# A change to a kernel

A Trainium2 kernel in raw Bass. Each change is traced through the code before it is run; then its result is given, and at the end why.

## The inputs

From the reference program:

~~~python
D_MODEL = 1024
BATCH = 1
SEQ = 512
DEPTH = 1
PLE_DIM = 256
D_FF = 2816
EPS = 1e-6
MLA_HEADS = 8
MLA_Q_RANK = 256
MLA_KV_RANK = 256
MLA_NOPE = 64
MLA_ROPE = 32
MLA_V = 64
ROPE_THETA = 10000.0
Q_BLOCK = 128
ML_HEADS = 4
ML_QK = 64
ML_V = 128
ML_CHUNK = 128
CONV_W = 5
N_DIR = 2
MLA_OUT = MLA_HEADS * MLA_V
ML_OUT = ML_HEADS * ML_V
IN_SPLITS = (MLA_Q_RANK, MLA_KV_RANK, MLA_ROPE, ML_HEADS * ML_QK, ML_HEADS * ML_QK, ML_OUT,
             N_DIR * ML_HEADS, N_DIR * ML_HEADS, ML_OUT, 2 * D_MODEL)
IN_WIDTH = sum(IN_SPLITS)
kernel_name = 'hybrid_mla_mlstm_macaron_encoder'
~~~

The reference program's inputs, by name, type and shape:

~~~text
x: float32 [1, 512, 1024]
p: float32 [1, 1, 512, 256]
positions: int32 [1, 512]
ffn1_pre_norm: float32 [1, 1024]
ffn1_post_norm: float32 [1, 1024]
ffn1_w_gate: float32 [1, 1024, 2816]
ffn1_w_up: float32 [1, 1024, 2816]
ffn1_w_down: float32 [1, 2816, 1024]
mix_pre_norm: float32 [1, 1024]
mix_post_norm: float32 [1, 1024]
w_in: float32 [1, 1024, 4144]
mla_q_norm: float32 [1, 256]
mla_kv_norm: float32 [1, 256]
mla_w_uq: float32 [1, 256, 768]
mla_w_uk: float32 [1, 256, 512]
mla_w_uv: float32 [1, 256, 512]
ml_conv_w: float32 [1, 5, 512]
ml_conv_b: float32 [1, 512]
ml_i_bias: float32 [1, 2, 4]
ml_f_bias: float32 [1, 2, 4]
ml_head_norm: float32 [1, 512]
w_branch_mla: float32 [1, 512, 1024]
w_branch_ml: float32 [1, 512, 1024]
w_out: float32 [1, 1024, 1024]
ffn2_pre_norm: float32 [1, 1024]
ffn2_post_norm: float32 [1, 1024]
ffn2_w_gate: float32 [1, 1024, 2816]
ffn2_w_up: float32 [1, 1024, 2816]
ffn2_w_down: float32 [1, 2816, 1024]
ple_pre_norm: float32 [1, 1024]
ple_post_norm: float32 [1, 1024]
ple_w_proj: float32 [1, 256, 1024]
ple_w_gate: float32 [1, 1024, 1024]
~~~

## The kernel

This version passes the check below. Parts that the changes do not touch are left out, as marked.

~~~python
from contextlib import ExitStack
import numpy as np
import concourse.bass as bass
from concourse import mybir
ALU = mybir.AluOpType
ACT = mybir.ActivationFunctionType
AX = mybir.AxisListType
F32 = mybir.dt.float32
F32R = mybir.dt.float32r
I32 = mybir.dt.int32
P = 128
S = 512
D = 1024
KD = D // P
TB = S // P
F = 2816
KF = F // P
PLE = 256
EPS = 1e-6
# ... lines 20 to 25 left out
RING = 4
CH = 1024
# ... lines 28 to 30 left out
C_MV = C_MK + MLH * MLQK
C_I = C_MV + MLH * MLV
C_F = C_I + 2 * MLH
# ... lines 34 to 40 stand in the diff
MQK = SPC + 1
UQ = MQK + 4
UK = UQ + 2
# ... lines 44 to 51 left out
EPA = WO + 8
UP2 = EPA + 1
DN2 = UP2 + UPN
# ... lines 55 to 66 left out
YBANK = [4, 5, 6, 7, 0, 1, 2, 3]
# ... lines 68 to 71 left out
E_CHUNK, E_BANKS = {2: EPA, 3: EPB}, [5, 6, 7, 3]
E_SPLIT = {2: (0, 3, 14, 24), 3: (0, 0, 12, 24)}
def loaded_totals():
# ... lines 75 to 80 stand in the diff
LOADED = loaded_totals()
def program(nc, w, const, out):
    ctx = ExitStack()
    with ctx:
        block_build(nc, w, const, out, ctx)
def block_build(nc, w, const, out, ctx):
# ... lines 87 to 99 left out
    v_hi = sb("v_hi", [P, KD, S], F32R)
    v_lo = sb("v_lo", [P, KD, S], F32R)
    w_raw = sb("w_raw", [P, RING, CH])
    w_hi = sb("w_hi", [P, RING, CH], F32R)
    w_lo = sb("w_lo", [P, RING, CH], F32R)
    r_b = sb("r_b", [P, S])
    sqacc = sb("sqacc", [P, S])
    scratch = sb("scratch", [P, 4, S])
    A0 = cursor[0]
    KB = 1024
    assert A0 % 2048 == 0
    ident = at("ident", [P, P], F32, A0 + 97 * KB)
# ... lines 112 to 119 stand in the diff
    vec_rows = ar("vec_rows", [P, P], 20)
    pos_i = ar("pos_i", [P, S], 94, I32)
# ... lines 122 to 159 left out
    B = [ctx.enter_context(nc.psum_tensor(f"bank{i}", [P, S], F32)) for i in range(8)]
    used = [0]
    def scol(n):
        a = used[0]
        used[0] += n
        assert used[0] <= 288
        return small[:, a:a + n]
    nw = [scol(16) for _ in range(4)]
    r1c = scol(4)
# ... lines 169 to 172 left out
    nb = scol(4)
    sums = scol(32)
    rsum = scol(4)
    halfpost = scol(16)
    decb = scol(16)
    den = scol(8)
    hsq = scol(16)
    hrs = scol(16)
    ifb = scol(2)
    sel = scol(2)
# ... lines 183 to 188 stand in the diff
    w_hi_done, w_lo_done, w_used = sem("w_hi_done"), sem("w_lo_done"), sem("w_used")
    consts_in, p_in = sem("consts_in"), sem("p_in")
    CONSTS = 16 * (len(VEC_ROWS) + 1)
    pool_step, dve_step, act_step = sem("pool_step"), sem("dve_step"), sem("act_step")
    pool_made, vecs_T, cols_ready = sem("pool_made"), sem("vecs_T"), sem("cols_ready")
    gains_in = sem("gains_in")
    X_PARTS = [(0, 2), (2, 4), (4, 6), (6, 8)]
    x_in = [sem(f"x_in{i}") for i in range(len(X_PARTS))]
    w0_second, w_hi_half, w_lo_half = sem("w0_second"), sem("w_hi_half"), sem("w_lo_half")
    ang_ready, cs_ready = sem("ang_ready"), sem("cs_ready")
    out_stored = sem("out_stored")
    m_out, Mb_in = sem("m_out"), [sem(f"Mb_in{d}") for d in range(2)]
    e_dram = nc.dram_tensor("e_rows", (P, 4, S), F32, kind="Internal").ap()
    m_dram = nc.dram_tensor("m_rows", (2, MLH, S), F32, kind="Internal").ap()
    class Signals(dict):
        def __init__(self, prefix):
            super().__init__()
            self.prefix = prefix
        def __missing__(self, name):
            self[name] = sem(f"{self.prefix}_{name}")
            return self[name]
    class Boundary:
        signals = Signals("boundary")
        PER = {"y_ready": (8, 7, 1, 7, 0), "y_copied": (0, 8, 8, 8, 0), "ysq_act": (0, 8, 8, 8, 8),
# ... lines 213 to 216 left out
        def __init__(self, n):
            self.n = n
        def __getitem__(self, name):
            return self.signals[name]
        def wait(self, eng, name, value):
            eng.wait_ge(self.signals[name], sum(self.PER[name][:self.n]) + value)
    bs = [Boundary(n) for n in range(5)]
    def three(o, ws, a_hi, a_lo, start, stop):
        whi, wlo = ws
        nc.tensor.matmul(o, whi, a_hi, start=start, stop=False)
        nc.tensor.matmul(o, whi, a_lo, start=False, stop=False)
        return nc.tensor.matmul(o, wlo, a_hi, start=False, stop=stop)
    def three_tm(o, ws, a_hi, a_lo, start, stop):
        whi, wlo = ws
        nc.tensor.matmul(o, a_hi, whi, start=start, stop=False)
        nc.tensor.matmul(o, a_hi, wlo, start=False, stop=False)
        return nc.tensor.matmul(o, a_lo, whi, start=False, stop=stop)
# ... lines 234 to 252 stand in the diff
        c = slice(512 * a, 512 * a + 512)
        sp.dma_start(w_raw[:, 0, c].rearrange("p (k c) -> p k c", k=2),
                     w["ffn1_w_gate"][0, 256 * a:256 * a + 256, 0:256].rearrange("(k p) c -> p k c", p=P)
                     ).then_inc(w_loaded[0] if a == 0 else w0_second, 16)
    def half_hi(act, n, a):
        c = slice(512 * a, 512 * a + 512)
        act.wait_ge(w_loaded[n], 16)
        if n == 0 and a == 1:
            act.wait_ge(w0_second, 16)
        nc.scalar.activation(w_hi[:, n, c], w_raw[:, n, c], ACT.Copy).then_inc(w_hi_half if a == 0 else w_hi_done, 1)
        hi_next[0] = n + a
    def half_lo(dve, n, a):
        c = slice(512 * a, 512 * a + 512)
        dve.wait_ge(w_hi_half if a == 0 else w_hi_done, n + 1)
        nc.vector.tensor_tensor(w_lo[:, n, c], w_raw[:, n, c], w_hi[:, n, c].bitcast(F32),
                                ALU.subtract).then_inc(w_lo_half if a == 0 else w_lo_done, 1)
        lo_next[0] = n + a
    hi_next, lo_next = [0], [0]
    def hi_upto(act, n):
        while hi_next[0] <= min(n, CHUNKS - 1):
            split_hi(act, hi_next[0])
            hi_next[0] += 1
    def lo_upto(dve, n):
        while lo_next[0] <= min(n, CHUNKS - 1):
            split_lo(dve, lo_next[0])
            lo_next[0] += 1
    def act_after(act, n):
        hi_upto(act, n + 3)
        act.wait_ge(w_used, n + 1)
    def dve_after(dve, n):
        lo_upto(dve, n + 3)
        dve.wait_ge(w_used, n + 1)
    dn, an, pn = [0], [0], [0]
    def dlink(dve, ins):
        dn[0] += 1
        ins.then_inc(dve_step, 1)
        dve.wait_ge(dve_step, dn[0])
# ... lines 290 to 292 left out
        act.wait_ge(act_step, an[0])
    def plink(pool, ins):
# ... lines 295 to 303 stand in the diff
        for k in range(3):
            dlink(dve, nc.vector.scalar_tensor_tensor(t, y, -0.5, y, ALU.mult, ALU.mult))
            dlink(dve, nc.vector.tensor_tensor(u, t, x, ALU.mult))
            last = nc.vector.scalar_tensor_tensor(dst if k == 2 else y, u, 1.5, y, ALU.add, ALU.mult)
            if k < 2:
                dlink(dve, last)
        return last
    def root_act(act, n):
        bs[n].wait(act, "r1_ready", 1)
# ... lines 313 to 321 stand in the diff
        dlink(dve, nc.vector.tensor_tensor(u, t, x, ALU.mult))
        return nc.vector.scalar_tensor_tensor(dst, u, 1.5, y, ALU.add, ALU.mult)
    def col(name, m):
        c = VEC[name] + m
        return cols[:, c:c + 1]
    def bcast_rows(o, c):
        for tb in range(TB):
            last = nc.tensor.matmul(o[:, tb * P:(tb + 1) * P], c[:, tb:tb + 1].broadcast_to([P, P]), ident[:],
# ... lines 330 to 336 left out
    def y_squares_pool(pool, n, p):
        b = bs[n]
        b.wait(pool, "ysq_act", p + 1)
        if p == 0:
            nc.gpsimd.tensor_copy(sqacc[:], scratch[:, 0, :]).then_inc(b["y_acc"], 1)
# ... lines 342 to 344 left out
    def y_sum(pe, n, p, first=False, last=False):
        b = bs[n]
        if p < ADDED[n]:
            b.wait(pe, "y_acc", ADDED[n])
            src = sqacc[:]
        else:
            b.wait(pe, "ysq_act", p + 1)
            src = scratch[:, p % 4, :]
# ... lines 353 to 360 left out
    def boundary_pe(pe, n):
# ... lines 362 to 366 left out
        y_sum(pe, n, 7, last=True)
# ... lines 368 to 372 left out
        b.wait(pe, "r1_ready", 2 if n == 1 else 1)
        b.wait(pe, "y_copied", KD)
        bcast_rows(B[R1_BANK], r1c).then_inc(b["r1b_ready"], 1)
# ... lines 376 to 379 left out
    def y_copy_dve(dve, n, p, ready):
        ready(dve, p)
        bs[n].wait(dve, "ysq_act", p + 1)
        nc.vector.tensor_copy(ys[:, p, :], ybank(p)).then_inc(bs[n]["y_copied"], 1)
    def y_square_act(act, n, p, ready):
        b = bs[n]
# ... lines 386 to 388 left out
        nc.scalar.activation(scratch[:, p % 4, :], ybank(p), ACT.Square).then_inc(b["ysq_act"], 1)
    def post_norm_dve(dve, n):
# ... lines 391 to 399 stand in the diff
    def h_tile_psum_dve(dve, n, m, post):
        b = bs[n]
# ... lines 402 to 406 left out
        nc.vector.scalar_tensor_tensor(h_bank(m), ys[:, m, :], post(m), B[R1_BANK][:], ALU.mult,
                                       ALU.mult).then_inc(b["t_ready"], 1)
        b.wait(dve, "t_ready", m + 1)
        nc.vector.tensor_tensor(h_bank(m), h_bank(m), h[:, m, :], ALU.add).then_inc(b["h_ready"], 1)
    def v_lo_psum_dve(dve, n, m, pre):
        b = bs[n]
        b.wait(dve, "h_kept", m + 1)
        nc.vector.scalar_tensor_tensor(v_lo[:, m, :], h_bank(m), pre(m), v_hi[:, m, :].bitcast(F32),
                                       ALU.mult, ALU.subtract).then_inc(b["v_ready"], 1)
    def boundary_dve(dve, n, post, pre, N):
# ... lines 417 to 419 left out
        bs[n].wait(dve, "r1b_ready", 1)
# ... lines 421 to 429 left out
    def v_tiles_psum_act(act, n, pre, N=None):
        b = bs[n]
        for m in range(KD):
            if n >= 2 and m == 2:
                hi_upto(act, N + 3)
            b.wait(act, "h_ready", m + 1)
            nc.scalar.activation(v_hi[:, m, :], h_bank(m), ACT.Copy, scale=pre(m)).then_inc(b["vhi_ready"], 1)
            nc.scalar.activation(h[:, m, :], h_bank(m), ACT.Copy).then_inc(b["h_kept"], 1)
            if n >= 2 and m == 0:
                e_act(act, n, 3)
            if m >= 4:
# ... lines 441 to 447 stand in the diff
            if m == 0:
                nc.gpsimd.tensor_copy(sqacc[:], scratch[:, 0, :]).then_inc(b["h_acc"], 1)
# ... lines 450 to 455 stand in the diff
            for j in js:
                if n == 0 and j < 2 and k == 0:
                    pe.wait_ge(w_lo_half, j + 1)
                elif k % 4 == (2 if n == 0 and j < 2 else 0):
                    pe.wait_ge(w_lo_done, N + j + 1)
            b.wait(pe, "vhi_ready", k + 1)
            for j in js:
                for f in range(2):
                    c = (k % 4) * 256 + f * P
                    o, (whi, wlo) = B[4 + 2 * (j % 2) + f], wv(N + j, c, c + P)
# ... lines 466 to 468 left out
            for j in js:
# ... lines 470 to 473 left out
                if k % 4 == 3:
                    last.then_inc(w_used, 1)
# ... lines 476 to 499 left out
        b.wait(pe, "h_acc", KD)
# ... lines 501 to 507 left out
    def lead_dve(dve, n, N):
        b = bs[n]
# ... lines 510 to 532 stand in the diff
            for j in range(loaded, 4):
                if N + j >= RING:
                    sp.wait_ge(w_lo_done, N + j - RING + 1)
# ... lines 536 to 593 stand in the diff
                        if k == tail[0]:
# ... lines 595 to 682 stand in the diff
        return lambda m: col(name, m)
    def ybank(p):
        return B[YBANK[p]][:]
    ms = Signals("mix")
    w_in = w["w_in"]
    def sp_chunk(sp, n, pieces):
        if n >= RING:
            sp.wait_ge(w_lo_done, n - RING + 1)
        for dst, src in pieces:
            sp.dma_start(dst, src).then_inc(w_loaded[n % RING], 16)
# ... lines 693 to 700 left out
    def mixer_sp(sp):
# ... lines 702 to 737 left out
        for j in range(8):
            g, half = (j % 2, j // 2) if j < 4 else (j // 2, j % 2)
# ... lines 740 to 748 left out
    def e_stored_act(act):
# ... lines 750 to 756 left out
        for kk in range(4):
# ... lines 758 to 781 left out
    def mixer_pe(pe):
# ... lines 783 to 868 left out
        for s in range(STEPS + 4):
            if s < STEPS:
                scores(s)
            if s >= 4:
# ... lines 873 to 875 left out
                c, kk = (s - 4) // 4, s % 4
# ... lines 877 to 942 left out
        for u in range(8):
# ... lines 944 to 952 left out
            first, final = u < 2, u >= 6
# ... lines 954 to 1000 left out
        for j in range(8):
            g, half = (j % 2, j // 2) if j < 4 else (j // 2, j % 2)
# ... lines 1003 to 1022 left out
    def conv_tap(dve, i):
# ... lines 1024 to 1026 left out
        src = conv_in[:, ct, j:j + S]
# ... lines 1028 to 1038 left out
    def mixer_dve(dve):
# ... lines 1040 to 1064 left out
        t0, t1 = scratch[:, 0, :], scratch[:, 1, :]
# ... lines 1066 to 1278 left out
    def mixer_act(act):
# ... lines 1280 to 1349 left out
        for d in range(2):
            act.wait_ge(ms["RQ_T"], d + 1)
            src = B[2 + d][:].rearrange("p (c q r) -> p c q r", c=4, q=4)
# ... lines 1353 to 1358 left out
        for d in range(2):
            for par in range(2):
                r = slice(64 * par, 64 * par + 64)
                src = B[3][r, 32 * d:32 * d + 32].rearrange("p (c r) -> p c r", c=4)[:, :, 4 * d + par:4 * d + par + 3:2]
# ... lines 1363 to 1464 left out
    def e_products_pe(pe, n, stretch):
# ... lines 1466 to 1469 left out
        for i in range(E_SPLIT[n][stretch], E_SPLIT[n][stretch + 1]):
            q, k, part = i // 6, i // 3 % 2, i % 3
            c = k * 512 + q * P
            whi, wlo = wv(chunk, c, c + P)
# ... lines 1474 to 1640 left out
    def vec_src(name):
        src = w[name][0]
        return src.rearrange("j (m p) -> (j m) p", p=P) if name == "ml_conv_w" else src.rearrange("(m p) -> m p", p=P)
    @block.sync
    def _(sp):
# ... lines 1646 to 1666 left out
        for j in range(8):
            half, g = (j // 2, j % 2) if j < 4 else (j % 2, j // 2)
            if j == 4:
                sp.wait_ge(p_in, 80)
                sp.wait_ge(w_used, DN2 + KF)
                sp.dma_start(e_sb[:, 0:4, :], e_dram).then_inc(p_in, 16)
            cols4(sp, PG + j, w["ple_w_gate"], half, 256 * g)
        for a in range(2):
            for tb in range(TB):
                sp.wait_ge(ps["o_out"], 4 * a + tb + 1)
                c = slice(512 * a, 512 * a + 512)
# ... lines 1678 to 1680 left out
    def _(pool):
        nc.gpsimd.memset(sqacc[:, 0:P], 1.0).then_inc(pool_made, 1)
        nc.gpsimd.memset(ones[:], 1.0).then_inc(pool_made, 1)
# ... lines 1684 to 1690 stand in the diff
        bs[1].wait(pool, "y_sum", 1)
        plink(pool, nc.gpsimd.memset(maskbig[:], 0.0))
        for d in range(2):
            sgn = 1 if d == 0 else -1
            nc.gpsimd.affine_select(out=maskbig[:, d, :], in_=maskbig[:, d, :], compare_op=ALU.is_ge, fill=BIG, base=0,
                                    pattern=[[sgn, P]], channel_multiplier=-sgn).then_inc(pool_made, 1)
# ... lines 1697 to 1703 stand in the diff
        gate_pool(pool)
    @block.vector
    def _(dve):
        b = bs[0]
        def x_tile(m):
            b.wait(dve, "vhi_ready", m + 1)
            nc.vector.scalar_tensor_tensor(v_lo[:, m, :], B[XBANK[m]][:], col("ffn1_pre_norm", m),
                                           v_hi[:, m, :].bitcast(F32), ALU.mult, ALU.subtract).then_inc(b["v_ready"], 1)
# ... lines 1712 to 1750 left out
        f1[2](dve, rope_angles, nope_ones)
        for p in range(KD):
            y_copy_dve(dve, 1, p, f1[4])
        boundary_dve(dve, 1, half_post(0), gain("mix_pre_norm"), CQ)
        mixer_dve(dve)
        for p in range(KD):
            if p == 4:
# ... lines 1758 to 1764 stand in the diff
        gate_dve(dve)
    @block.scalar
    def _(act):
        act.dma_start(vec_rows[0:8, :], vec_src("ffn1_pre_norm")).then_inc(gains_in, 16)
        act.wait_ge(pool_made, 2)
        nc.scalar.activation(sums[:, 0:1], ones[:, 0:1], ACT.Square)
        b = bs[0]
        def x_hi(m):
            b.wait(act, "y_ready", m + 1)
            nc.scalar.activation(v_hi[:, m, :], B[XBANK[m]][:], ACT.Copy, scale=col("ffn1_pre_norm", m)).then_inc(b["vhi_ready"], 1)
        def x_square(m):
            b.wait(act, "h_ready", m + 1)
            if m >= 4:
                b.wait(act, "h_acc", m - 3)
            nc.scalar.activation(scratch[:, m % 4, :], h[:, m, :], ACT.Square).then_inc(b["hsq_ready"], 1)
# ... lines 1780 to 1881 left out
~~~

## The check

Each version is built for the chip and then run in the instruction-level simulator with its race detector on. The run must end, and the outputs must be finite and agree with the reference within bounds. A version can fail by a data race, a semaphore race, a deadlock, NaN or inf, wrong values, a read of memory that it has not written, or a refusal by the build. The simulator fills memory that was never written with NaN and refuses most reads of bytes that still belong to an earlier tile. The race detector takes semaphore waits and drains, with what follows from them, as order. Queue order serves between TensorE's matmuls and transposes, except in the row-tile case below; on another engine it does not order a compute instruction's write after an earlier compute instruction's read, whatever the distance. It also counts as data races, when nothing orders them, two engines on one PSUM bank and 32-partition quadrant, reads included; two matmuls from different row tiles of one tiling mode into one bank and quadrant; and two Pool instructions in which different Q7 cores both read or both write the same 16 partitions, the cores being counted from each operand's start partition. A wait on an engine's compute instruction covers its earlier compute instructions. Most reads of SBUF or PSUM bytes last written under another tensor's name are refused, padding included.

## Change 1, to the kernel above

~~~diff
--- before.py
+++ after.py
@@ -34,7 +34,9 @@
 C_MO = C_F + 2 * MLH
 C_G = C_MO + MLH * MLV
 UP1 = 0
-UPN = 4 * (F // 256)
+LEADS = 2
+NI = F // 256
+UPN = 4 * LEADS
 DN1 = UP1 + UPN
 CQ = DN1 + KF
 SPC = CQ + 4
@@ -75,6 +77,8 @@
     dmas = {SPC: 5, UQ: 6, UQ + 1: 6}
     slot, out = [0] * RING, []
     for n in range(CHUNKS):
+        if n in (DN1, DN2):
+            slot = [a + 16 * (NI - LEADS) for a in slot]
         slot[n % RING] += 16 * dmas.get(n, 1)
         out.append(slot[n % RING])
     return out
@@ -112,8 +116,12 @@
     assert A0 + 97 * KB + 512 <= nc.sbuf_usable_end, (A0, nc.sbuf_usable_end)
     def ar(name, shape, kb, dt=F32):
         return at(name, shape, dt, A0 + int(kb * KB))
-    prod_hi = ar("prod_hi", [P, KF, S], 0, F32R)
-    prod_lo = ar("prod_lo", [P, KF, S], 44, F32R)
+    prod = ar("prod", [P, KF, S], 0)
+    vraw = ar("vraw", [P, KD, S], 28)
+    T_hi = ar("T_hi", [P, 4, 4, 256], 44, F32R)
+    T_lo = ar("T_lo", [P, 4, 4, 256], 60, F32R)
+    wsum = ar("wsum", [P, 4, 4, P], 76)
+    T1_raw = ar("T1_raw", [P, 4, 256], 84)
     ys = ar("ys", [P, KD, S], 0)
     tbuf = ar("tbuf", [P, 2, S], 90)
     x_tm = ar("x_tm", [P, TB, D], 0)
@@ -183,6 +191,7 @@
     mc = [scol(4), scol(4)]
     dcy = [scol(4), scol(4)]
     D8 = [scol(32), scol(32)]
+    epsr = scol(4)
     def sem(name):
         return ctx.enter_context(nc.semaphore(name))
     w_loaded = [sem(f"w_loaded{s}") for s in range(RING)]
@@ -234,19 +243,22 @@
     def wv(n, a, b):
         s = n % RING
         return w_hi[:, s, a:b], w_lo[:, s, a:b]
-    def split_hi(act, n, it=0):
+    hi_free = {}
+    def split_hi(act, n):
         if n >= CHUNKS:
             return
         s = n % RING
-        act.wait_ge(w_loaded[s], LOADED[n] + 16 * it)
-        if n >= RING or not isinstance(it, int):
-            act.wait_ge(w_used, n - RING + 1 + 4 * it)
+        act.wait_ge(w_loaded[s], LOADED[n])
+        if n in hi_free:
+            act.wait_ge(*hi_free[n])
+        elif n >= RING:
+            act.wait_ge(w_used, n - RING + 1)
         nc.scalar.activation(w_hi[:, s, :], w_raw[:, s, :], ACT.Copy).then_inc(w_hi_done, 1)
-    def split_lo(dve, n, it=0):
+    def split_lo(dve, n):
         if n >= CHUNKS:
             return
         s = n % RING
-        dve.wait_ge(w_hi_done, n + 1 + 4 * it)
+        dve.wait_ge(w_hi_done, n + 1)
         nc.vector.tensor_tensor(w_lo[:, s, :], w_raw[:, s, :], w_hi[:, s, :].bitcast(F32),
                                 ALU.subtract).then_inc(w_lo_done, 1)
     def first_chunk_half_sp(sp, a):
@@ -295,9 +307,13 @@
         pn[0] += 1
         ins.then_inc(pool_step, 1)
         pool.wait_ge(pool_step, pn[0])
-    def rsqrt(dve, dst, src, n, inv):
+    def mean_eps(x, src, inv, eps):
+        if eps is None:
+            return nc.vector.tensor_scalar(x, src, inv, EPS, ALU.mult, ALU.add)
+        return nc.vector.scalar_tensor_tensor(x, src, inv, eps, ALU.mult, ALU.add)
+    def rsqrt(dve, dst, src, n, inv, eps=None):
         x, y, t, u = (a[:, 0:n] for a in nw)
-        dlink(dve, nc.vector.tensor_scalar(x, src, inv, EPS, ALU.mult, ALU.add))
+        dlink(dve, mean_eps(x, src, inv, eps))
         dlink(dve, nc.vector.tensor_scalar(t.bitcast(I32), x.bitcast(I32), 1, None, ALU.logical_shift_right))
         dlink(dve, nc.vector.tensor_scalar(y.bitcast(I32), t.bitcast(I32), -1.0, float(0x5F3759DF),
                                            ALU.mult, ALU.add))
@@ -313,9 +329,9 @@
         nc.scalar.activation(nw[3][:, 0:TB], nw[0][:, 0:TB], ACT.Sqrt).then_inc(bs[n]["r1_root"], 1)
     def root_table_act():
         nc.scalar.activation(sums[:, 0:1], ones[:, 0:1], ACT.Sqrt)
-    def rsqrt_by_act(dve, n, dst, src, inv):
+    def rsqrt_by_act(dve, n, dst, src, inv, eps=None):
         x, y, t, u = (a[:, 0:TB] for a in nw)
-        nc.vector.tensor_scalar(x, src, inv, EPS, ALU.mult, ALU.add).then_inc(bs[n]["r1_ready"], 1)
+        mean_eps(x, src, inv, eps).then_inc(bs[n]["r1_ready"], 1)
         bs[n].wait(dve, "r1_root", 1)
         dlink(dve, nc.vector.reciprocal(y, u))
         dlink(dve, nc.vector.scalar_tensor_tensor(t, y, -0.5, y, ALU.mult, ALU.mult))
@@ -391,9 +407,9 @@
         b = bs[n]
         b.wait(dve, "y_sum", 1)
         if n == 1:
-            root = rsqrt_by_act(dve, n, r1c, B[YBANK[0]][:, 0:TB], 1.0 / D)
+            root = rsqrt_by_act(dve, n, r1c, B[YBANK[0]][:, 0:TB], 1.0 / D, epsr)
         else:
-            root = rsqrt(dve, r1c, B[YBANK[0]][:, 0:TB], TB, 1.0 / D)
+            root = rsqrt(dve, r1c, B[YBANK[0]][:, 0:TB], TB, 1.0 / D, epsr if n == 3 else None)
         root.then_inc(b["r1_ready"], 1)
     def h_bank(m):
         return B[H_BANKS[m % 3]][:]
@@ -441,7 +457,7 @@
                 b.wait(act, "h_acc", m - 3)
             b.wait(act, "h_kept", m + 1)
             nc.scalar.activation(scratch[:, m % 4, :], h[:, m, :], ACT.Square).then_inc(b["hsq_ready"], 1)
-    def h_squares_pool(pool, n):
+    def h_squares_pool(pool, n, beside=None):
         b = bs[n]
         for m in range(KD):
             b.wait(pool, "hsq_ready", m + 1)
@@ -450,6 +466,11 @@
             else:
                 b.wait(pool, "h_acc", m)
                 nc.gpsimd.tensor_tensor(sqacc[:], sqacc[:], scratch[:, m % 4, :], ALU.add).then_inc(b["h_acc"], 1)
+            if beside is not None and m < 5:
+                beside(m)
+        if beside is not None:
+            for m in range(5, KD):
+                beside(m)
     def lead_pe(pe, n, N, x_tiles=None):
         b = bs[n]
         def chunks(k, js):
@@ -510,23 +531,56 @@
         lo_upto(dve, N + 4)
         b.wait(dve, "h2_ready", 1)
         rsqrt(dve, rc, B[HSTAT_BANK][:, 0:TB], TB, 1.0 / D).then_inc(b["r2_ready"], 1)
+        if n in (0, 2):
+            dlink(dve, nc.vector.tensor_scalar(epsr, nw[0][:, 0:TB], EPS, None, ALU.mult))
         lo_upto(dve, N + 5)
         b.wait(dve, "r2b_ready", 1)
         nc.vector.tensor_copy(r_b[:], B[R2_BANK][:]).then_inc(b["rb_ready"], 1)
         b.wait(dve, "rb_ready", 1)
     def lead_act(act, n, N):
         hi_upto(act, N + 5)
-    def ffn(n, N, DN, wg, wu, wd):
-        gate0, silu0 = sem(f"f{n}_gate0"), sem(f"f{n}_silu0")
-        gate_scaled, silu_done = sem(f"f{n}_gate_scaled"), sem(f"f{n}_silu_done")
-        silu_r, prod_done = sem(f"f{n}_silu_r"), sem(f"f{n}_prod_done")
-        phi, prod_ready = sem(f"f{n}_phi"), sem(f"f{n}_prod_ready")
-        NI = F // 256
+    class Block:
+        signals = Signals("ffn")
+        PAIRS = NI - LEADS
+        PER = {"mm": 14 * PAIRS, "post": 8 * PAIRS, "rcopy": 6 * PAIRS, "s_sum": 8 * PAIRS, "s_hi": 8 * PAIRS,
+               "s_lo": 8 * PAIRS, "lead_out": 4 * LEADS, "gate_scaled": NI, "silu_done": NI, "prod_ready": NI, "phi": KF,
+               "plo": KF, "vraw_ready": KD, "t_raw": 4, "t_hi": 4, "t_lo": 4}
+        def __init__(self, n):
+            self.n = n
+        def __getitem__(self, name):
+            return self.signals[name]
+        def before(self, name):
+            return self.n * self.PER[name]
+        def wait(self, eng, name, value):
+            eng.wait_ge(self.signals[name], value + self.before(name))
+    def ffn(n, N, DN, wg, wu, wd, pre):
+        own = Block(n // 2)
         yb = bs[n + 1]
+        QUADS = 2 * (NI - LEADS)
+        T1, T2, T4, T3 = range(4)
+        FREED = (1, 5, 6, 7)
+        POST0 = 8
+        for g in range(4):
+            hi_free[DN + g] = (own["mm"], own.before("mm") + 7 * (QUADS - 1) + FREED[g])
+        def halves(ap):
+            return ap.rearrange("p (k c) -> p k c", k=4)
+        def raw_blocks(q):
+            a, b = (halves(w_raw[:, (N + 2 * q + e) % RING, :]) for e in range(2))
+            return a[:, :, 0:P], b[:, :, 0:P], a[:, :, P:2 * P], b[:, :, P:2 * P]
+        def raw_loaded(qd, e):
+            j = 2 * (qd % 2) + e
+            return w_loaded[(N + j) % RING], LOADED[N + 4 * (LEADS - 1) + j] + 16 * (qd // 2 + 1)
+        def lead_tiles(p):
+            return prod[:, 4 * p + 4:4 * p + 8, :]
+        def pair_tiles(p):
+            return lead_tiles(p) if p < LEADS else scratch[:, :, :]
+        def split_slot(tile, k):
+            s = k % 4
+            return tile[:, s // 2, 2 * (s % 2):2 * (s % 2) + 2, :].rearrange("p a c -> p (a c)")
         def sp_load(sp, i, j):
             m = N + j
-            up, half = (j // 2, j % 2) if not isinstance(i, int) else (j % 2, j // 2)
-            src = (wu if up else wg)[0, half * 512:half * 512 + 512, bass.ds(i * 256, 256)]
+            up, half = (j // 2, j % 2) if i > 0 else (j % 2, j // 2)
+            src = (wu if up else wg)[0, half * 512:half * 512 + 512, i * 256:i * 256 + 256]
             sp.dma_start(w_raw[:, m % RING, :].rearrange("p (k c) -> p k c", k=4),
                          src.rearrange("(k p) c -> p k c", p=P)).then_inc(w_loaded[m % RING], 16)
         def sp_prog(sp, loaded=0, after_lead=None):
@@ -536,58 +590,97 @@
                 sp_load(sp, 0, j)
             if after_lead is not None:
                 after_lead(sp)
-            with sp.Fori(1, NI) as i:
+            for i in range(1, NI):
                 for j in range(4):
-                    sp.wait_ge(w_lo_done, 4 * i + (N + j - RING + 1))
+                    if i <= LEADS:
+                        sp.wait_ge(w_lo_done, N + 4 * (i - 1) + j + 1)
+                    else:
+                        qd = 2 * (i - LEADS - 1) + j // 2
+                        own.wait(sp, "s_sum", 4 * qd + 4)
+                        own.wait(sp, "s_lo", 4 * qd + 2)
                     sp_load(sp, i, j)
-            def down(k, j):
-                m = DN + j
-                sp.wait_ge(w_lo_done, k + (DN - RING + 1))
-                sp.dma_start(w_raw[:, m % RING, :], wd[0, bass.ds(k * P, P), :]).then_inc(w_loaded[m % RING], 16)
-            with sp.Fori(0, KF // 4) as i:
-                for j in range(4):
-                    down(4 * i + j, j)
-            for j in range(KF // 4 * 4, KF):
-                down(j, j)
+            for k in range(KF):
+                m = DN + k
+                if k < RING:
+                    qd = QUADS - 2 + k // 2
+                    own.wait(sp, "s_sum", 4 * qd + 4)
+                    own.wait(sp, "s_lo", 4 * qd + 2)
+                else:
+                    sp.wait_ge(w_lo_done, m - RING + 1)
+                sp.dma_start(w_raw[:, m % RING, :], wd[0, k * P:k * P + P, :]).then_inc(w_loaded[m % RING], 16)
+        def block_pe(pe, i, q):
+            b = 4 - 4 * q
+            def product(g, off, step, a_hi, a_lo, bank, half, start):
+                s = (N + g) % RING
+                for kk in range(4):
+                    c = off + step * kk
+                    whi, wlo = w_hi[:, s, c:c + P], w_lo[:, s, c:c + P]
+                    o = B[b + bank][:, 256 * half:256 * half + 256]
+                    nc.tensor.matmul(o, whi, a_hi(kk), start=(start and kk == 0), stop=False, skip_group_check=True)
+                    nc.tensor.matmul(o, whi, a_lo(kk), start=False, stop=False, skip_group_check=True)
+                    last = nc.tensor.matmul(o, wlo, a_hi(kk), start=False, stop=(kk == 3), skip_group_check=True)
+                last.then_inc(own["mm"], 1)
+            def weights(g):
+                own.wait(pe, "s_lo", 8 * i + (4 * q + g + 1 - 8 * LEADS))
+            def v(half, t):
+                return [lambda kk, v_=v_: v_[:, 4 * half + kk, 256 * t:256 * t + 256] for v_ in (v_hi, v_lo)]
+            def T(x):
+                return [lambda kk, t_=t_: t_[:, x, kk, :] for t_ in (T_hi, T_lo)]
+            own.wait(pe, "post", 8 * i + (4 * q - 4 + POST0 - 8 * LEADS))
+            own.wait(pe, "lead_out", 4 + 4 * q)
+            weights(0)
+            product(0, 0, P, *v(0, 0), 0, 0, True)
+            weights(1)
+            product(1, 0, 2 * P, *v(1, 0), 1, 0, True)
+            weights(2)
+            own.wait(pe, "t_lo", T1 + 1)
+            product(2, 0, P, *T(T1), 2, 1, True)
+            weights(3)
+            own.wait(pe, "t_lo", T2 + 1)
+            own.wait(pe, "rcopy", 6 * i + (3 * q + 1 - 6 * LEADS))
+            product(3, 0, P, *T(T2), 0, 0, False)
+            own.wait(pe, "t_lo", T4 + 1)
+            product(1, P, 2 * P, *T(T4), 2, 0, False)
+            own.wait(pe, "t_lo", T3 + 1)
+            own.wait(pe, "rcopy", 6 * i + (3 * q + 2 - 6 * LEADS))
+            product(2, 4 * P, P, *T(T3), 0, 0, False)
+            product(3, 4 * P, P, *v(1, 1), 3, 0, True)
         def pe_prog(pe, x_tiles=None):
             lead_pe(pe, n, N, x_tiles)
-            with pe.Fori(1, NI) as i:
-                for j in range(4):
-                    pe.wait_ge(w_lo_done, 4 * i + (N + j + 1))
-                    if j == 0:
-                        pe.wait_ge(gate_scaled, 2 * i)
-                    if j == 2:
-                        pe.wait_ge(prod_done, 2 * i)
-                    for kk in range(4):
-                        k = 4 * (j % 2) + kk
-                        for f in range(2):
-                            c = kk * 256 + f * P
-                            last = three(B[2 * (j // 2) + f][:], wv(N + j, c, c + P), v_hi[:, k, :], v_lo[:, k, :],
-                                         k == 0, k == KD - 1)
-                    last.then_inc(w_used, 1)
+            for j in range(4):
+                pe.wait_ge(w_lo_done, N + 4 + j + 1)
+                if j == 2:
+                    bs[n].wait(pe, "rb_ready", 1)
+                for kk in range(4):
+                    k = 4 * (j % 2) + kk
+                    for f in range(2):
+                        c = kk * 256 + f * P
+                        last = three(B[2 * (j // 2) + f][:], wv(N + j, c, c + P), v_hi[:, k, :], v_lo[:, k, :],
+                                     k == 0, k == KD - 1)
+                last.then_inc(w_used, 1)
+            with pe.Fori(LEADS, NI) as i:
+                for q in range(2):
+                    block_pe(pe, i, q)
             def down(k, j, first=False):
                 pe.wait_ge(w_lo_done, k + (DN + 1))
-                ph = prod_hi[:, k, :] if isinstance(k, int) else prod_hi[:, bass.ds(k, 1), :].rearrange("p a s -> p (a s)")
-                pl = prod_lo[:, k, :] if isinstance(k, int) else prod_lo[:, bass.ds(k, 1), :].rearrange("p a s -> p (a s)")
+                own.wait(pe, "plo", k + 1)
                 for m in range(KD):
-                    if first and m == 4:
-                        pe.wait_ge(gate_scaled, 2 * NI)
-                    if first and m == 6:
-                        pe.wait_ge(prod_done, 2 * NI)
-                    last = three(B[YBANK[m]][:], wv(DN + j, m * P, (m + 1) * P), ph, pl, first, False)
+                    if first and m in (0, 4):
+                        own.wait(pe, "post", POST0 + 4 * (QUADS - 1 + m // 4))
+                    last = three(B[YBANK[m]][:], wv(DN + j, m * P, (m + 1) * P), split_slot(T_hi, j), split_slot(T_lo, j),
+                                 first, False)
                 last.then_inc(w_used, 1)
-            pe.wait_ge(prod_ready, 2 * (NI - 1))
             for k in range(4):
                 down(k, k, first=(k == 0))
             with pe.Fori(1, KF // 4) as i:
                 for j in range(4):
                     down(4 * i + j, j)
-            pe.wait_ge(prod_ready, 2 * NI)
             tail = range(KF // 4 * 4, KF)
             pe.wait_ge(w_lo_done, DN + KF)
+            own.wait(pe, "plo", KF)
             for m in range(KD):
                 for k in tail:
-                    last = three(B[YBANK[m]][:], wv(DN + k, m * P, (m + 1) * P), prod_hi[:, k, :], prod_lo[:, k, :],
+                    last = three(B[YBANK[m]][:], wv(DN + k, m * P, (m + 1) * P), split_slot(T_hi, k), split_slot(T_lo, k),
                                  False, k == KF - 1)
                     if m == KD - 1:
                         last.then_inc(w_used, 1)
@@ -595,88 +688,234 @@
                             y_sum(pe, n + 1, 6, first=True)
                 if m < KD - 1:
                     last.then_inc(yb["y_ready"], 1)
-        def gates_dve(dve, i, first):
-            for f in range(2):
-                dve.wait_ge(w_used, 4 * i + (N + (3 if first else 2)))
-                if not first:
-                    dve.wait_ge(prod_ready, 2 * i + f - 1)
-                nc.vector.tensor_tensor(scratch[:, f, :], B[(4 if first else 0) + f][:], r_b[:],
-                                        ALU.mult).then_inc(gate0 if first else gate_scaled, 1)
-            for f in range(2):
-                dve.wait_ge(silu0 if first else silu_done, (f + 1) if first else 2 * i + (f - 1))
-                nc.vector.tensor_tensor(scratch[:, f, :], scratch[:, f, :], r_b[:], ALU.mult).then_inc(silu_r, 1)
-        def ups_dve(dve, i, first):
-            dve.wait_ge(w_used, 4 * i + (N + 4))
-            for f in range(2):
-                dve.wait_ge(silu_r, 2 * i + (f + 1))
-                if not first:
-                    dve.wait_ge(phi, 2 * i + (f - 1))
-                nc.vector.tensor_tensor(scratch[:, 2 + f, :], B[(6 if first else 2) + f][:], scratch[:, f, :],
-                                        ALU.mult).then_inc(prod_done, 1)
-            for f in range(2):
-                dve.wait_ge(phi, 2 * i + (f + 1))
-                o = prod_lo[:, 2 * i + f, :] if first else prod_lo[:, bass.ds(2 * i + f, 1), :].rearrange("p a s -> p (a s)")
-                hh = prod_hi[:, 2 * i + f, :] if first else prod_hi[:, bass.ds(2 * i + f, 1), :].rearrange("p a s -> p (a s)")
-                nc.vector.tensor_tensor(o, scratch[:, 2 + f, :], hh.bitcast(F32), ALU.subtract).then_inc(prod_ready, 1)
-        def dve_prog(dve, between=None, late=None):
-            dve.sem_inc(gate_scaled, 2)
+        def gate_scale_dve(dve, p):
+            if p < LEADS:
+                own.wait(dve, "lead_out", 4 * p + 2)
+            else:
+                own.wait(dve, "post", POST0 + 4 * (2 * (p - LEADS) + 1))
+            G = pair_tiles(p)[:, 0:2, :]
+            nc.vector.tensor_tensor(G, G, r_b[:, None, :].broadcast_to([P, 2, S]), ALU.mult).then_inc(own["gate_scaled"], 1)
+        def prod_dve(dve, p):
+            if p < LEADS:
+                own.wait(dve, "lead_out", 4 * p + 4)
+            else:
+                own.wait(dve, "post", POST0 + 4 * (2 * (p - LEADS) + 2))
+            own.wait(dve, "silu_done", p + 1)
+            X = pair_tiles(p)
+            nc.vector.tensor_tensor(prod[:, 2 * p:2 * p + 2, :], X[:, 0:2, :], X[:, 2:4, :], ALU.mult).then_inc(own["prod_ready"], 1)
+        def silu_act(act, p):
+            own.wait(act, "gate_scaled", p + 1)
+            G = pair_tiles(p)[:, 0:2, :]
+            nc.scalar.activation(G, G, ACT.Silu).then_inc(own["silu_done"], 1)
+        def group_ap(g, q):
+            if g == 1:
+                return w_raw[:, (N + 2 * q + 1) % RING, :], slice(0, CH)
+            if g == 0:
+                return raw_blocks(q)[0], slice(0, CH // 2)
+            return wsum[:, 2 * g - 4:2 * g - 2, :, :].rearrange("p a k c -> p (a k c)"), slice(0, CH)
+        def group_hi(act, qd, g):
+            if qd == QUADS:
+                hi_upto(act, DN + g)
+                return
+            if g < 2:
+                act.wait_ge(*raw_loaded(qd, g))
+            else:
+                own.wait(act, "s_sum", 4 * qd + 2 * g - 2)
+            if qd == 0:
+                act.wait_ge(w_used, N + 4 * (LEADS - 1) + g + 1)
+            else:
+                own.wait(act, "mm", 7 * (qd - 1) + FREED[g])
+            src, c = group_ap(g, qd % 2)
+            o = w_hi[:, (N + g) % RING, c]
+            nc.scalar.activation(halves(o) if g == 0 else o, src, ACT.Copy).then_inc(own["s_hi"], 1)
+        def group_lo(dve, qd, g):
+            if qd == QUADS:
+                lo_upto(dve, DN + g)
+                return
+            own.wait(dve, "s_hi", 4 * qd + g + 1)
+            src, c = group_ap(g, qd % 2)
+            o, hh = w_lo[:, (N + g) % RING, c], w_hi[:, (N + g) % RING, c].bitcast(F32)
+            if g == 0:
+                o, hh = halves(o), halves(hh)
+            nc.vector.tensor_tensor(o, src, hh, ALU.subtract).then_inc(own["s_lo"], 1)
+        def T_source(x):
+            return (T1_raw[:], vraw[:, 0:4, 0:256], vraw[:, 4:8, 0:256], vraw[:, 0:4, 256:512])[x]
+        def T_hi_act(act, x):
+            own.wait(act, "t_raw", x + 1)
+            nc.scalar.activation(T_hi[:, x, :, :], T_source(x), ACT.Copy).then_inc(own["t_hi"], 1)
+        def T_lo_dve(dve, x):
+            own.wait(dve, "t_hi", x + 1)
+            nc.vector.tensor_tensor(T_lo[:, x, :, :], T_source(x), T_hi[:, x, :, :].bitcast(F32),
+                                    ALU.subtract).then_inc(own["t_lo"], 1)
+        def T_raw_dve(dve, x):
+            a, b = {T1: (vraw[:, 0:4, 256:512], vraw[:, 0:4, 0:256]), T2: (vraw[:, 4:8, 256:512], T1_raw[:]),
+                    T4: (vraw[:, 4:8, 0:256], vraw[:, 0:4, 0:256]), T3: (vraw[:, 4:8, 256:512], vraw[:, 0:4, 256:512])}[x]
+            if x == T1:
+                own.wait(dve, "vraw_ready", KD)
+            if x in (T2, T4):
+                own.wait(dve, "t_raw", x)
+            nc.vector.tensor_tensor(T_source(x), a, b, ALU.subtract).then_inc(own["t_raw"], 1)
+        def phi_act(act, k):
+            own.wait(act, "prod_ready", k // 2 + 1)
+            if k < 4:
+                own.wait(act, "mm", 7 * (QUADS - 1) + 3 + k // 2)
+            else:
+                act.wait_ge(w_used, DN + k - 3)
+            nc.scalar.activation(split_slot(T_hi, k), prod[:, k, :], ACT.Copy).then_inc(own["phi"], 1)
+        def plo_dve(dve, k):
+            own.wait(dve, "phi", k + 1)
+            nc.vector.tensor_tensor(split_slot(T_lo, k), prod[:, k, :], split_slot(T_hi, k).bitcast(F32),
+                                    ALU.subtract).then_inc(own["plo"], 1)
+        def posts_dve(dve, qd, stage):
+            q = qd % 2
+            b = 4 - 4 * q
+            X = scratch[:, 2 * q:2 * q + 2, :]
+            t0, t1 = slice(0, 256), slice(256, 512)
+            if stage == 0:
+                own.wait(dve, "rcopy", 3 * qd + 1)
+                own.wait(dve, "mm", 7 * qd + 2)
+                nc.vector.tensor_tensor(X[:, 0, t0], X[:, 0, t0], B[b + 1][:, t0], ALU.add).then_inc(own["post"], 1)
+            elif stage == 1:
+                own.wait(dve, "rcopy", 3 * qd + 2)
+                own.wait(dve, "mm", 7 * qd + 3)
+                nc.vector.tensor_tensor(X[:, 0, t1], X[:, 0, t1], B[b + 2][:, t1], ALU.add).then_inc(own["post"], 1)
+            elif stage == 2:
+                own.wait(dve, "rcopy", 3 * qd + 3)
+                own.wait(dve, "mm", 7 * qd + 6)
+                nc.vector.tensor_tensor(X[:, 1, :], X[:, 1, :], B[b + 2][:], ALU.add).then_inc(own["post"], 1)
+            else:
+                own.wait(dve, "mm", 7 * qd + 7)
+                own.wait(dve, "post", POST0 + 4 * qd + 2)
+                nc.vector.tensor_tensor(X[:, 0, t1], X[:, 0, t1], B[b + 3][:, t0], ALU.add).then_inc(own["post"], 1)
+        def dve_prog(dve, between=None, late=None, arena_free=None):
+            if n == 0:
+                dve.sem_inc(own["post"], POST0)
             lead_dve(dve, n, N)
-            gates_dve(dve, 0, True)
+            gate_scale_dve(dve, 0)
+            T_raw_dve(dve, T1)
             lo_upto(dve, N + 6)
-            ups_dve(dve, 0, True)
-            assert lo_next[0] == N + 7
-            with dve.Fori(1, NI) as i:
-                for j in range(3):
-                    split_lo(dve, N + 3 + j, i)
-                gates_dve(dve, i, False)
-                split_lo(dve, N + 6, i)
-                ups_dve(dve, i, False)
+            T_raw_dve(dve, T2)
+            prod_dve(dve, 0)
+            T_raw_dve(dve, T4)
+            T_raw_dve(dve, T3)
+            lo_upto(dve, N + 7)
+            for x in range(4):
+                T_lo_dve(dve, x)
+            group_lo(dve, 0, 0)
+            group_lo(dve, 0, 1)
+            gate_scale_dve(dve, 1)
+            group_lo(dve, 0, 2)
+            group_lo(dve, 0, 3)
+            prod_dve(dve, 1)
+            if arena_free is not None:
+                arena_free(dve)
+            for qd in range(QUADS):
+                posts_dve(dve, qd, 0)
+                group_lo(dve, qd + 1, 0)
+                posts_dve(dve, qd, 1)
+                group_lo(dve, qd + 1, 1)
+                posts_dve(dve, qd, 2)
+                group_lo(dve, qd + 1, 2)
+                if qd == QUADS - 1:
+                    plo_dve(dve, 0)
+                posts_dve(dve, qd, 3)
+                group_lo(dve, qd + 1, 3)
+                if qd % 2 == 0:
+                    gate_scale_dve(dve, LEADS + qd // 2)
+                else:
+                    prod_dve(dve, LEADS + qd // 2)
+            for k in range(1, 4):
+                plo_dve(dve, k)
             if between is not None:
                 between()
-            with dve.Fori(0, KF // 4) as i:
-                for j in range(4):
-                    split_lo(dve, DN + 3 + j, i)
+            for k in range(4, KF):
+                lo_upto(dve, DN + k)
+                plo_dve(dve, k)
             if late is not None:
                 late()
-            lo_next[0] = DN + 3 + KF // 4 * 4
             lo_upto(dve, DN + KF + 1)
-        def silu_act(act, i, first):
+        def lead_out_act(act, p, up):
             for f in range(2):
-                act.wait_ge(gate0 if first else gate_scaled, (f + 1) if first else 2 * i + (f + 1))
-                nc.scalar.activation(scratch[:, f, :], scratch[:, f, :], ACT.Silu).then_inc(silu0 if first else silu_done, 1)
-        def phi_act(act, i, first):
-            for f in range(2):
-                act.wait_ge(prod_done, 2 * i + (f + 1))
-                o = prod_hi[:, 2 * i + f, :] if first else prod_hi[:, bass.ds(2 * i + f, 1), :].rearrange("p a s -> p (a s)")
-                nc.scalar.activation(o, scratch[:, 2 + f, :], ACT.Copy).then_inc(phi, 1)
+                act.wait_ge(w_used, N + 4 * p + (4 if up else 3 if p == 0 else 2))
+                nc.scalar.activation(lead_tiles(p)[:, 2 * up + f, :], B[4 - 4 * p + 2 * up + f][:], ACT.Copy).then_inc(own["lead_out"], 1)
+        def r_copy_act(act, qd, e):
+            if qd >= 2 and e == 0:
+                own.wait(act, "prod_ready", LEADS + qd // 2)
+            own.wait(act, "mm", 7 * qd + (1, 4, 6)[e])
+            A = B[4 - 4 * (qd % 2)][:, 0:256]
+            X = scratch[:, 2 * (qd % 2):2 * (qd % 2) + 2, :]
+            if e < 2:
+                nc.scalar.activation(X[:, 0, 256 * e:256 * e + 256], A, ACT.Copy).then_inc(own["rcopy"], 1)
+            else:
+                nc.scalar.activation(X[:, 1, :].rearrange("p (t c) -> p t c", t=2), A[:, None, :].broadcast_to([P, 2, 256]),
+                                     ACT.Copy).then_inc(own["rcopy"], 1)
         def act_prog(act, late=None, arena_free=None):
             lead_act(act, n, N)
-            silu_act(act, 0, True)
+            lead_out_act(act, 0, 0)
             hi_upto(act, N + 6)
-            phi_act(act, 0, True)
+            lead_out_act(act, 0, 1)
+            silu_act(act, 0)
+            T_hi_act(act, T1)
+            hi_upto(act, N + 7)
+            for x in (T2, T4, T3):
+                T_hi_act(act, x)
             if arena_free is not None:
                 arena_free(act)
-            with act.Fori(1, NI) as i:
-                for j in range(3):
-                    split_hi(act, N + 3 + j, i)
-                silu_act(act, i, False)
-                split_hi(act, N + 6, i)
-                phi_act(act, i, False)
-            with act.Fori(0, KF // 4) as i:
-                for j in range(4):
-                    split_hi(act, DN + 3 + j, i)
+            bs[n].wait(act, "h_acc", KD)
+            group_hi(act, 0, 0)
+            group_hi(act, 0, 1)
+            lead_out_act(act, 1, 0)
+            group_hi(act, 0, 2)
+            silu_act(act, 1)
+            group_hi(act, 0, 3)
+            lead_out_act(act, 1, 1)
+            for qd in range(QUADS):
+                r_copy_act(act, qd, 0)
+                group_hi(act, qd + 1, 0)
+                if qd % 2 == 1:
+                    silu_act(act, LEADS + qd // 2)
+                r_copy_act(act, qd, 1)
+                group_hi(act, qd + 1, 1)
+                r_copy_act(act, qd, 2)
+                group_hi(act, qd + 1, 2)
+                if qd == QUADS - 1:
+                    phi_act(act, 0)
+                group_hi(act, qd + 1, 3)
+            for k in range(1, 4):
+                phi_act(act, k)
+            for k in range(4, KF):
+                hi_upto(act, DN + k)
+                phi_act(act, k)
             if late is not None:
                 late()
-            hi_next[0] = DN + 3 + KF // 4 * 4
             hi_upto(act, DN + KF + 1)
+        def pool_prog(pool):
+            def keep_raw(m):
+                nc.gpsimd.tensor_scalar(vraw[:, m, :], h[:, m, :], pre(m), None, ALU.mult).then_inc(own["vraw_ready"], 1)
+            h_squares_pool(pool, n, keep_raw)
+            for qd in range(QUADS):
+                A11, A12, A21, A22 = raw_blocks(qd % 2)
+                S1, S3, S2, S4 = (wsum[:, a, :, :] for a in range(4))
+                for e in range(2):
+                    pool.wait_ge(*raw_loaded(qd, e))
+                if qd >= 1:
+                    own.wait(pool, "s_lo", 4 * (qd - 1) + 3)
+                nc.gpsimd.tensor_tensor(S1, A21, A22, ALU.add).then_inc(own["s_sum"], 1)
+                nc.gpsimd.tensor_tensor(S3, A11, A21, ALU.subtract).then_inc(own["s_sum"], 1)
+                if qd >= 1:
+                    own.wait(pool, "s_lo", 4 * (qd - 1) + 4)
+                own.wait(pool, "s_sum", 4 * qd + 1)
+                nc.gpsimd.tensor_tensor(S2, S1, A11, ALU.subtract).then_inc(own["s_sum"], 1)
+                own.wait(pool, "s_sum", 4 * qd + 3)
+                nc.gpsimd.tensor_tensor(S4, A12, S2, ALU.subtract).then_inc(own["s_sum"], 1)
         def y_wait(eng, p):
             if p < KD - 1:
                 yb.wait(eng, "y_ready", p + 1)
             else:
                 eng.wait_ge(w_used, DN + KF)
-        return sp_prog, pe_prog, dve_prog, act_prog, y_wait, sp_load
-    f1 = ffn(0, UP1, DN1, w["ffn1_w_gate"], w["ffn1_w_up"], w["ffn1_w_down"])
-    f2 = ffn(2, UP2, DN2, w["ffn2_w_gate"], w["ffn2_w_up"], w["ffn2_w_down"])
+        return sp_prog, pe_prog, dve_prog, act_prog, y_wait, sp_load, pool_prog
+    f1 = ffn(0, UP1, DN1, w["ffn1_w_gate"], w["ffn1_w_up"], w["ffn1_w_down"], lambda m: col("ffn1_pre_norm", m))
+    f2 = ffn(2, UP2, DN2, w["ffn2_w_gate"], w["ffn2_w_up"], w["ffn2_w_down"], lambda m: col("ffn2_pre_norm", m))
     def half_post(a):
         return lambda m: halfpost[:, 8 * a + m:8 * a + m + 1]
     def gain(name):
@@ -1684,7 +1923,7 @@
         plink(pool, nc.gpsimd.memset(ident[:], 0.0))
         nc.gpsimd.affine_select(out=ident[:], in_=ident[:], compare_op=ALU.not_equal, fill=1.0, base=0,
                                 pattern=[[-1, P]], channel_multiplier=1).then_inc(pool_made, 1)
-        h_squares_pool(pool, 0)
+        f1[6](pool)
         for p in range(ADDED[1]):
             y_squares_pool(pool, 1, p)
         h_squares_pool(pool, 1)
@@ -1697,7 +1936,7 @@
         mixer_pool(pool)
         for p in range(ADDED[2]):
             y_squares_pool(pool, 2, p)
-        h_squares_pool(pool, 2)
+        f2[6](pool)
         for p in range(ADDED[3]):
             y_squares_pool(pool, 3, p)
         h_squares_pool(pool, 3)
@@ -1758,7 +1997,7 @@
                 pT_dve(dve)
             y_copy_dve(dve, 2, p, y_wo(dve_after))
         boundary_dve(dve, 2, gain("mix_post_norm"), gain("ffn2_pre_norm"), UP2)
-        f2[2](dve)
+        f2[2](dve, None, None, e_stored_act)
         for p in range(KD):
             y_copy_dve(dve, 3, p, f2[4])
         boundary_dve(dve, 3, half_post(1), gain("ple_pre_norm"), PG)
~~~

### Trace

1. Hunks in order.
- `UPN` becomes 8, so `DN1` = 8; `LOADED` gains 16·9 per slot at `DN1`, `DN2`.
- Arena: `prod` 0–44 KiB, `vraw` 28–44, `T_hi` 44–60, `T_lo` 60–76, `wsum` 76–84, `T1_raw` 84–88.
- `epsr`, `mean_eps`: the post-norm eps becomes a [P,4] tensor.
- `split_hi` loses `it` and gains `hi_free`.
- `h_squares_pool` gains `beside`.
- `lead_dve` writes `epsr`.
- `ffn` is rewritten: `Block` semaphores, two lead pairs, 18 Strassen-Winograd quads over banks 4–7 and 0–3, and split slots in `T_hi`/`T_lo` for the down projection.
- Pool runs `pool_prog`; FFN2's DVE gets `e_stored_act`.

2. `LOADED`. Each slot takes 2 lead loads and 9 quad loads. `raw_loaded(0,0)` = `LOADED[4]`+16 = 48, the third load of slot 0. `LOADED[8]` = 32+144+16 = 192, the twelfth load. The counts agree.

3. Algebra.
- Bank b holds A11·B11 = P1, then gains S2·T2, then S3·T3.
- Bank b+1 gets A12·B21 (slot 1, offset 0, step 2P), so C11 = P1+P2.
- Slot 2 holds `wsum[0:2]` = S1, S3; slot 3 holds S2, S4.
- C12 = (P1+P6) + S1·T1 + S4·B22, from stages 1 and 3.
- T2 = B22−T1; `T4` here is B21−T2 = −T4, so C21 = U3 + A22·(B21−T2) has the right sign.
- C22 = U3 + S1·T1, from bank b+2 half 1.
- Bank b+2: half 1 uses `start=True`, half 0 later uses `start=False`. The Trainium skill, "PSUM — Partial Sum Buffer", states that the first flag clears the bits of the whole bank, so the later group overwrites on its own columns. This is the allowed idiom.
- Scaling: gate × `r_b`, up unscaled, so y carries 1/r per token. `epsr` = EPS·x compensates, since rsqrt(mean(y²)·x + EPS·x) absorbs the factor. The values are consistent.

4. In-place T on `vraw`. T2 overwrites B11 after `t_raw` ≥ 1 covers T1's read. `T4` waits `t_raw` ≥ 2. T3 writes `vraw[:,0:4,256:512]`, which T1 read; the wait on 2 covers it. T3 reads B22, which no T step overwrites. Closed.

5. PSUM banks against other engines.
- Stage 0 reads bank b+1, which PE writes only in product 2, after `mm` ≥ 7qd+2.
- Stage 1 reads `B[b + 2][:, t1]` after `mm` ≥ 7qd+3. Product 5 writes `B[b + 2]` half 0. Does anything separate them? PE before product 5 waits only `t_lo`, and before product 4 `rcopy` ≥ 3qd+1. Neither follows `post` stage 1.
- DVE stage 1 also waits `rcopy` ≥ 3qd+2. That copy follows `mm` ≥ 7qd+4 only. PE runs product 5 straight after product 4, with no wait on DVE.
- Later waits: product 6 waits `rcopy` 3qd+2, which orders it after ACT, not after DVE. DVE stage 1 does not wait for `mm` ≥ 7qd+5.
- Real numbers, qd = 0, b = 4: ACT waits `mm` ≥ 4, copies bank 4, `rcopy` = 2; DVE reads bank 6 columns 256–511; PE's product 5 writes bank 6 columns 0–255.
- An indirect order? Before stage 1, DVE runs `group_lo(1,0)`, which waits `s_hi` ≥ 5, that is `group_hi(1,0)`, which waited `mm` ≥ FREED[0] = 1. ACT's order is `r_copy(0,0)`, `group_hi(1,0)`, `r_copy(0,1)`. `group_hi(1,1)`, which waits `mm` ≥ 5, comes after `r_copy(0,1)`, and DVE's `group_lo(1,1)` comes after stage 1. So the highest `mm` known to DVE at stage 1 is 4.
- For odd qd, `silu_act` precedes `r_copy(qd,1)`; it follows `gate_scale`, which depends on the previous quad only.
- The same page says that different columns of one bank and quadrant still collide. The read of bank b+2 and product 5's write are unordered on every quad, on all 128 partitions.

6. Bank b against ACT. `r_copy` 0 waits `mm` 1; product 4 waits `rcopy` 1. `r_copy` 1 waits `mm` 4; product 6 waits `rcopy` 2. `r_copy` 2 waits `mm` 6, and the next use of the bank at qd+2 waits `post` ≥ 8+4(qd+2)−4, all posts of qd+1, which cover it. With i = 2, q = 0 the wait is 16−4+8−16 = 4, met by the seed of 8.

7. Failures that could precede step 5.
- Pool's `keep_raw(0)` writes `vraw` at 28–30 KiB, reading `h` after `hsq_ready`. `ys` and `x_tm` cover 0–16 KiB, `vec_rows` sits at 20 KiB; no overlap for n = 0.
- `lead_tiles(0)` = `prod[4:8]` at 8–16 KiB overlaps `x_tm`; the x phase is left out, and PE's `w_used` ≥ 3 follows the waits on `vhi_ready`.
- `lead_tiles(1)` = `prod[8:12]` at 16–24 KiB covers `vec_rows`; ACT writes it late, and the transposing lines are left out.
- `epsr`: its `tensor_scalar` reads `nw[0]`, written under `dlink`. It is read in `post_norm_dve` on the same engine after its own `dlink`.
- Lead pair 1 writes banks 0–3; j = 2 waits `rb_ready`. `R2_BANK` and `HSTAT_BANK` are not printed.
- `group_hi(0,g)` waits `w_used` ≥ 5+g, matching pair 1's chunk in slot g.
- SP at i = 2 waits `w_lo_done` ≥ 5+j, reached by `lo_upto(N+7)`.

8. Deadlock check at the start. ACT's `T_hi(T1)` needs `t_raw` 1, which DVE gives after `gate_scale(0)` and `vraw_ready` 8. Pool needs `hsq_ready`, issued earlier on ACT. `hi_upto(N+7)` needs `w_used` ≥ 4. `lead_out(1,1)` needs `w_used` ≥ 8 from pair 1, which needs only `w_lo_done` 8 and `rb_ready`. No cycle appears before quad 0.

9. Semaphores in FFN2. `post`: FFN1 ends at 8+72 = 80; `before` = 72, so FFN2's waits at 72+8+… continue with no reseed. `w_used` counts 8 lead + 22 down, matching the chunk numbering. `phi_act` for k ≥ 4 waits `w_used` ≥ DN+k−3, which is down k−4. For k < 4 it waits `mm` 3 or 4 of the last quad, the last readers of T1 and T2; slots 0–1 lie in T1 and slots 2–3 in T2.

10. Legality. The posts take one PSUM input each. Pool touches SBUF only, on all 128 partitions with matching starts. The matmul outputs are 256 fp32 columns. `mean_eps` has one PSUM input and one SBUF input. How the builder treats `skip_group_check` and the broadcast operands is not settled; the Trainium skill does not say.

11. Weighing. The arithmetic and the counts hold, and no deadlock shows. The certain fault is step 5: DVE's stage 1 read of bank b+2 is unordered against PE's product 5 write into the same bank, first at qd = 0 on bank 6, on every schedule as the detector counts order. The forecast is a data race through a PSUM bank conflict.

Verdict before the run: it fails with a data race (chance of passing: 6 in 100).

### Result

The version failed with a data race.

~~~text
PsumBankConflict: PSUM bank conflict (core 0): DVE READ(bank6) and the earlier PE WRITE(bank6) both use PSUM bank 6, partitions 0-31, and nothing orders them: the earlier instruction is PE instruction #306 and engine DVE is only synchronized with PE instructions through #294.
Prior Instruction I-6246 :  PE Matmult out=[dt.float32@bank6_set:[[512, 128], [1, 256]]] in=[dt.float32r@T_hi_64_set+2816:[[4096, 128], [1, 256]], dt.float32r@w_lo_57_set+1920:[[4096, 128], [1, 128]]] start_tensor_calc=False stop_tensor_calc=True tile_size=(128, 128) tile_position=(0, 0)  update:S[ffn_mm]++1
Current Instruction I-1362 : DVE TensorTensor wait:S[ffn_mm]>=3 out=[dt.float32@scratch_60_set+256:[[2048, 128], [1, 256]]] in=[dt.float32@scratch_60_set+256:[[2048, 128], [1, 256]], dt.float32@bank6_set+256:[[512, 128], [1, 256]]] op=AluOpType.add  update:S[ffn_post]++1
~~~

## Trying a fix

Step 5 found this fault. DVE's read is stage 1's `B[b + 2][:, t1]` at `7 * qd + 3`; PE #306 ends product 5, twelve matmuls after #294, product 4, known through `rcopy`. The read must follow product 5: raising its own count suffices without a new PE wait.

~~~diff
--- before.py
+++ after.py
@@ -778,5 +778,5 @@
             elif stage == 1:
                 own.wait(dve, "rcopy", 3 * qd + 2)
-                own.wait(dve, "mm", 7 * qd + 3)
+                own.wait(dve, "mm", 7 * qd + 5)
                 nc.vector.tensor_tensor(X[:, 0, t1], X[:, 0, t1], B[b + 2][:, t1], ALU.add).then_inc(own["post"], 1)
             elif stage == 2:
~~~

Product 5 is the quad's last write to bank b+2, and the bank's next writer waits for this quad's posts, so the read is enclosed on both sides. Product 5 needs only `t_lo` and weights already split, nothing from stage 1, so no cycle arises. Stages 0, 2 and 3 already follow their banks' last writes. The remaining risk is a fault later in the quads, the down projection or FFN2's arena, whose aliases are partly unprinted. Chance of passing: 77 in 100.

The patched version passed the check.

The patched version passed: the wait cures the fault, because stage 1 now follows the fifth product, the quad's last write to its bank. It was not run on a chip. The read gives up its place beside that product. The run also showed no fault in the unprinted arena aliases, which the forecast doubted.

## Why change 1 failed

The Trainium skill, "PSUM — Partial Sum Buffer", decides it: two engines on one bank and quadrant need a semaphore order, even on disjoint columns. On a chip, accesses that overlap in time raise `PSUM_COLLISION`, and readers mostly get wrong data. Before the change each gate or up bank held one group, which `gates_dve` and `ups_dve` read after the `w_used` of its last chunk.

The trace in hindsight. The forecast was right, and step 5 decided it.

One clause of step 6 is false: `post` ≥ 8+4(qd+2)−4 = 8+4(qd+1) counts all posts of quad qd, not of qd+1. The conclusion still holds, since stage 2 of quad qd waits `rcopy` ≥ 3qd+3 and so covers `r_copy` 2.

Step 5's "with no wait on DVE" is too wide: `t_lo` is counted by DVE, in `T_lo_dve`. Those increments come before the first quad, so they order no post, and the finding stands. Step 10's 256 columns hold for the quads' products only. The lead and down products write whole banks of 512 fp32 columns, which is still within the limit of one bank.

Step 6's wait of 4 at i = 2, q = 0 orders nothing in FFN1, where the seed meets it; banks 4–7 are freed there by `lead_out` ≥ 4. Step 7 rested on left-out lines (the x phase, `vec_rows`, `R2_BANK`, `HSTAT_BANK`), and step 10 left `skip_group_check` and the broadcast operands open. The patched version builds and passes with one wait changed, which settles these doubts for the build and the simulator only. The trace named no second fault, and the run showed none.

To carry over. When matmul groups share a PSUM bank, list every product that writes it. For each VectorE or ScalarE access to the same bank and 32-partition quadrant, check that the access is ordered after the product or the product after the access, whichever columns the two touch. A wait for the product that made the columns being read does not order the products issued after it.
